# A change to a kernel

A Trainium2 kernel in raw Bass. Each change is traced through the code before it is run; then its result is given, and at the end why.

## The inputs

From the reference program:

~~~python
D_MODEL = 1024
BATCH = 1
SEQ = 256
DEPTH = 2
D_MIX = D_MODEL
SSD_INNER = D_MODEL // 2
SSD_HEAD_DIM = 64
SSD_HEADS = SSD_INNER // SSD_HEAD_DIM
SSD_GROUPS = 2
SSD_HEADS_PER_GROUP = SSD_HEADS // SSD_GROUPS
SSD_STATE = 64
SSD_CONV = 4
SSD_CHUNK = 128
SSD_CONV_DIM = SSD_INNER + 2 * SSD_GROUPS * SSD_STATE
DT_MIN = 0.001
DT_MAX = 0.1
MLA_HEADS = 4
MLA_Q_RANK = D_MODEL // 4
MLA_KV_RANK = D_MODEL // 8
MLA_NOPE = 64
MLA_ROPE = 32
MLA_V = 64
MLA_OUT = MLA_HEADS * MLA_V
MLA_SCALE = (MLA_NOPE + MLA_ROPE) ** -0.5
MLA_Q_BLOCK = 128
ROPE_THETA = 10000.0
GM_GROUPS = 4
GM_GROUP_DIM = 64
GM_WIDTH = GM_GROUPS * GM_GROUP_DIM
GM_CHUNK = 128
IN_SIZES = (SSD_INNER, SSD_INNER, SSD_GROUPS * SSD_STATE, SSD_GROUPS * SSD_STATE, SSD_HEADS,
            MLA_Q_RANK, MLA_KV_RANK, MLA_ROPE, GM_WIDTH, GM_WIDTH)
D_IN = sum(IN_SIZES)
D_FF = 2816
N_EXPERTS = 8
TOP_K = 2
DN_ALPHA = (2 * DEPTH) ** 0.25
DN_BETA = (8 * DEPTH) ** -0.25
LN_EPS = 1e-5
RMS_EPS = 1e-6
def setup_inputs(seed=0):
    out = dict(first_inputs(seed))
    for name, value in second_inputs(seed + 1).items():
        if name != "x":
            out[name + "_2"] = value
    return out
def setup_inputs(seed=0):
    import zlib
    import numpy as np
    out = dict(_drawn_inputs(seed))
    spreads = {}
    factors = {'ssd_conv_b': 3.813,
     'ssd_d': 4.956,
     'ssd_norm_w': 4.964,
     'mla_q_norm': 8.0,
     'mla_kv_norm': 8.0,
     'gm_ln_g': 8.0,
     'gm_ln_b': 8.0,
     'b_mod_2': 3.017,
     'norm_mix_2': 8.0,
     'moba_q_norm_2': 8.0,
     'moba_k_norm_2': 8.0,
     'moba_out_norm_2': 8.0,
     'diff_q_norm_2': 8.0,
     'diff_k_norm_2': 8.0,
     'diff_lambda_2': 4.617,
     'diff_subln_2': 8.0,
     'norm_ffn_2': 7.094}
    for name, (base, spread) in spreads.items():
        noise = np.random.default_rng([zlib.crc32(name.encode()), seed]).standard_normal(out[name].shape)
        drawn = base * np.exp(spread * noise) if base else spread * noise
        out[name] = __import__('jax').numpy.asarray(drawn.astype(out[name].dtype))
    for name, factor in factors.items():
        out[name] = (out[name] * factor).astype(out[name].dtype)
    return out
~~~

## The kernel

This version passes the check below. Parts that the changes do not touch are left out, as marked.

~~~python
from contextlib import ExitStack, nullcontext
import concourse.bass as bass
from concourse import mybir
F32 = mybir.dt.float32
I32 = mybir.dt.int32
F32R = mybir.dt.float32r
ALU = mybir.AluOpType
ACT = mybir.ActivationFunctionType
AXX = mybir.AxisListType.X
ALPHA = (2 * 2) ** 0.25
LAM_INIT = [0.2, 0.35550906759096926]
MLA_SCALE = 96 ** -0.5
# ... lines 13 to 17 left out
C_ID, C_TRI, C_MASK, C_SM, C_IOTA, C_ROPE, C_INV, C_ONE = 0, 128, 256, 640, 768, 896, 960, 968
# ... lines 19 to 30 left out
    def wait_ge(self, sem, value):
        return self
    def then_inc(self, sem, by):
        return self
# ... lines 35 to 53 left out
        before, self.held[b] = self.held[b], key
# ... lines 55 to 58 left out
def hybrid_kernel(nc, a, out):
    ctx = ExitStack()
    with ctx:
# ... lines 62 to 87 left out
        cols = sb("cols", [128, 8, 16])
# ... lines 89 to 96 left out
        small = sb("small", [128, 2, 24])
# ... lines 98 to 124 left out
        bank = [ctx.enter_context(nc.psum_tensor(f"bank{i}", [128, 512], F32)) for i in range(8)]
        Y = [bank[0:2], bank[2:4]]
# ... lines 127 to 136 left out
        ones = cst[:, C_ONE:C_ONE + 128]
# ... lines 138 to 164 left out
        ov1 = Y[0][0][:, :].rearrange("p (t h d) -> p t h d", t=2, h=4)
        GB = PT[:, 0:2048].rearrange("p (g t c) -> p g t c", g=2, t=2)
        VT = PT[:, 2048:4096].rearrange("p (t c) -> p t c", t=2)
        ov2 = [Y[0][t][:, :].rearrange("p (h d) -> p h d", h=8) for t in range(2)]
# ... lines 169 to 198 left out
                columns[name] = st[:, column[0]:column[0] + n]
                column[0] += n
            return columns[name]
        def bc(v, shape):
            return v.to_broadcast(shape)
        def acc_of(j):
            return acc[:, 1024 * j:1024 * j + 1024]
        ED = [[v.rearrange("p (h l) -> p h l", h=8) for v in pair] for pair in ((gate[1][:, :], gate[2][:, :]), (gate[0][:, :], gate[1][:, :]))]
        def sums_at(m, j):
            if m == 2 and j < 2:
# ... lines 209 to 215 stand in the diff
        def block(key, *parts):
            where[key] = len(plan)
            plan.append((key, parts))
        def kview(n, c):
            return lambda t: t[:, 0:n * c].rearrange("p (k c) -> p k c", k=n)
        def krows(w):
            return w.rearrange("(k p) c -> p k c", p=128)
        def mod_src(m):
            if m < 4:
                return a["ada_w"][m // 2, m % 2]
            return a["w_mod_2"][(m - 4) // 2, :, 3072 * (m % 2):3072 * (m % 2) + 3072]
        def mods(*which):
            return [(("mod", m, j, p), (kview(2, 1024), krows(mod_src(m)[256 * p:256 * p + 256, 1024 * j:1024 * j + 1024])))
                    for m, j in which for p in range(4)]
# ... lines 230 to 232 left out
        def rowblocks(key, w):
            return [((*key, i), (kview(2, 1024), krows(w[256 * i:256 * i + 256, :]))) for i in ((2, 3, 0, 1) if key[0] == "wout" else range(4))]
# ... lines 235 to 238 left out
        def ffn_blocks(*experts):
            res = []
            groups = [(x, g) for x in experts for g in range(6)]
            for G in range(len(groups) + 1):
                if G < len(groups):
                    (key, w1, w3, w2), g = groups[G]
                    for n, w in (("w1", w1), ("w3", w3)):
                        for k in halves_of(g):
                            if g < 5:
                                res.append(((*key, n, g, k), (kview(4, 512), krows(w[512 * k:512 * k + 512, 512 * g:512 * g + 512]))))
                            else:
                                res.append(((*key, n, g, k), (kview(8, 256), krows(w[:, 2560:2816]))))
                if G:
                    (key, w1, w3, w2), g = groups[G - 1]
                    for i in results_of(g):
                        res.append(((*key, "w2", i), (kview(2, 1024), krows(w2[256 * i:256 * i + 256, :]))))
            return res
        def weave(main, extra, lead=2, tail=1):
            res, e = [], 0
            for i, b in enumerate(main):
                res.append(b)
                upto = min(len(extra), max(0, -(-(i + 1 - lead) * len(extra) // (len(main) - lead - tail))))
                res += extra[e:upto]
                e = upto
            return res
        def put_blocks(blocks):
            for b in blocks:
                block(*b)
        first_mods, first_win = mods((0, 0), (0, 1)), win_blocks(0)
        put_blocks(first_mods + first_win[:1])
        own, next_ = mods((0, 2)), mods((1, 0), (1, 1))
        for i, n in enumerate((0, 1, 1, 1, 1, 2, 2)):
# ... lines 271 to 286 stand in the diff
        turn_of = {key: i for i, key in enumerate(split)}
        moe0, moe1 = turn_of["moe", 0, "w1", 0, 0], turn_of["moe", 7, "w2", 10]
        EARLY = 2
        STAGE = [("win", 0, 1280), ("ffn", 0, "w1", 0, 0), ("win", 1, 1280), ("moe", 0, "w1", 0, 0),
                 ("win2", 0, 0), ("ffn2", 0, "w1", 0, 0), ("win2", 1, 0), ("ffn2", 1, "w1", 0, 0)]
        END = [("wout", 0, 1), ("ffn", 0, "w2", 10), ("wout", 1, 1), ("moe", 0, "w1", 0, 0),
               ("wout2", 0, 3), ("ffn2", 0, "w2", 10), ("wout2", 1, 3), ("ffn2", 1, "w2", 10)]
        sums = {}
        TOGETHER = (1, 2, 3, 5, 6, 7)
        for m in range(8):
            for j in range(3):
                if (m, j) == (0, 2):
                    sums[turn_of["win", 0, 1024]] = [(0, 2)]
                    continue
                if m in TOGETHER and j < 2:
                    continue
                if j == 2 and m >= 6:
                    sums.setdefault(turn_of[("win2", 1, 2) if m == 6 else ("wout2", 1, 1)], []).append((m, j))
                    continue
                n = where["mod", m, j, 3]
                i = 2 + next((turn_of[k] for k, _ in plan[n:] if k in turn_of), len(split))
                while i < len(split) and (split[i][2] == "w3" or split[i][2] == "w1" and split[i][4] == 1):
                    i += 1
# ... lines 310 to 319 stand in the diff
                self.part = part
                self.prod, self.turn, self.small = (signal(f"{part}_{n}") for n in ("prod", "turn", "small"))
                self.hi, self.act = (signal(f"{part}_{n}") for n in ("hi", "act"))
                self.lo, self.vec = (signal(f"{part}_{n}") for n in ("lo", "vec"))
            def all(self):
                return self.prod, self.turn, self.small, self.hi, self.act, self.lo, self.vec
        main, many, few = Signals("main"), Signals("many"), Signals("few")
        s_acc, s_pool, s_drain = signal("acc"), signal("pool"), [signal("drain_" + e) for e in ("pe", "act", "dve")]
        s_ring = [signal(f"ring{i}", 16) for i in range(NS)]
        s_c2, s_cst, s_x, s_pa, s_pb, s_pd, s_sm, s_ang = (signal(n, 16) for n in ("c2", "cst", "x", "pa", "pb", "pd", "sm", "ang"))
# ... lines 330 to 335 left out
        def at(*name):
            if counting[0]:
                return main.act.sem, 0
            return when[name]
        def home(s, i):
            return s.part if moe0 + EARLY <= i <= moe1 else "main"
        def used_in(s, i):
            return s.part if moe0 <= i <= moe1 else "main"
        def use_of(s, key):
            return "use", "main" if key in WHOLE else used_in(s, turn_of[key]), key
        def tile_of(i):
            return ring_hi[i % NH], ring_lo[where[split[i]] % NS]
        def feeds(s, key):
            i = turn_of[key]
            return min(i + 2, moe1) if moe0 <= i <= moe1 else ahead(i)
        def buffers_before(key, g):
            if g >= 2:
                return key, g - 2
            return (("moe", key[1] - 1), g + 4) if key[0] == "moe" and key[1] else None
        def group_before(key, g):
            if g:
                return key, g - 1
            return (("moe", key[1] - 1), 5) if key[0] == "moe" and key[1] else None
        def ahead(i, look=2):
            for k in range(i + 2, i + look + 1):
                if k >= len(split) or (split[k][0:2] != split[i][0:2] and split[k][0] in ("win", "ffn", "win2", "ffn2", "moe")):
                    return min(k - 1, len(split) - 1)
            return min(i + look, len(split) - 1, moe0 + EARLY - 1 if i < moe0 else len(split))
        def tensor_program(pe):
# ... lines 365 to 383 left out
            def gemv(key):
                _, m, j, p = key
                w, ps = ring[where[key] % NS][:, :].rearrange("p (k c) -> p k c", k=2), Y[0][j]
                R.of_key["sum", m, j] = ps
                pe.wait_ge(*at("c silu"))
                pe.wait_ge(*at("arrived", where[key]))
                for k in range(2):
                    col = 2 * p + k + (0 if m < 4 else 8)
                    for i in range(8):
                        x = pe.matmul(ps[:, i:i + 1], w[:, k, 128 * i:128 * i + 128], csil[:, col:col + 1], start=p == 0 and k == 0 and i == 0, stop=False)
                x.then_inc(*main.prod(("mod used", m, j, p)))
            def first_gate(p):
                key = "mod", 0, 2, p
# ... lines 397 to 399 left out
                    for h in range(2):
                        psum2("gatesum", 0, h)
                pe.wait_ge(*at("arrived", where[key]))
                for k in range(2):
                    for h in range(2):
                        x = pe.matmul(R2.of("gatesum", 0, h)[:, :], bc(csil[:, 2 * p + k:2 * p + k + 1], [128, 128]), w[:, k, 512 * h:512 * h + 512],
                                      start=p == 0 and k == 0, stop=False)
                x.then_inc(*main.prod(("mod used", 0, 2, p)))
                if p == 3:
                    pe.wait_ge(*at("bias", 0, 2))
# ... lines 410 to 415 stand in the diff
                for i in range(8):
                    x = pe.matmul(ps[:, i:i + 1], v[:, 128 * i:128 * i + 128], ones[:, 0:1], start=False, stop=i == 7)
                x.then_inc(*main.small(("sum", 0, j)))
            def together(m):
                ps = psum("together", m)
                for j in range(2):
                    pe.wait_ge(*at("acc", m, j))
                    for i in range(8):
                        x = pe.matmul(ps[:, 8 * j + i:8 * j + i + 1], sums_at(m, j)[0][:, 128 * i:128 * i + 128], ones[:, 0:1], start=True, stop=True)
# ... lines 425 to 431 stand in the diff
                        ps = psum("sum", m, j)
                        pe.wait_ge(*at("acc", m, j))
                        for i in range(8):
                            x = pe.matmul(ps[:, i:i + 1], v[:, 128 * i:128 * i + 128], ones[:, 0:1], start=True, stop=True)
                        x.then_inc(*main.small(("sum", m, j)))
                    else:
                        pe.wait_ge(*at("acc", m, j))
                        for h in range(2):
                            ps = psum("gatesum", m, h)
                            x = pe.matmul(ps[:, :], ones, v[:, 512 * h:512 * h + 512], start=True, stop=True)
                            x.then_inc(*main.small(("gatesum", m, h), ("sum", m, j)))
# ... lines 443 to 464 left out
            def out_products(name, l, i, t, first, last):
                wh, wl = weights(main, name, l, i)
                for k in range(2):
                    kc, z = 2 * i + k, slice(128 * t, 128 * t + 128)
                    for h in range(2):
                        c = slice(1024 * k + 512 * h, 1024 * k + 512 * h + 512)
                        x = product(Y[t][h][:, :], hh[:, kc, z], yl[:, kc, z], wh[:, c], wl[:, c], first and k == 0, last and k == 1)
                return x
            def last_blocks(name, l, *blocks):
                for i in blocks:
                    summed(turn_of[name, l, i])
                for t in range(2):
                    for h in range(2):
                        for i in blocks:
# ... lines 479 to 481 left out
                            for k in range(2):
                                kc, z, c = 2 * i + k, slice(128 * t, 128 * t + 128), slice(1024 * k + 512 * h, 1024 * k + 512 * h + 512)
                                x = product(Y[t][h][:, :], hh[:, kc, z], yl[:, kc, z], wh[:, c], wl[:, c], False, i == blocks[-1] and k == 1)
                            if i == blocks[-1]:
                                x.then_inc(*main.prod(("Y", name, l, t, h), *([("use", "main", (name, l, i))] if t and h else [])))
# ... lines 487 to 499 left out
            def up(s, key, g, n, m, fresh):
                if n == "w1" and key[0] != "moe":
# ... lines 502 to 515 left out
            def down(s, key, i, tiles, y_free):
                if key[0] != "moe" and 0 in tiles:
# ... lines 518 to 523 left out
                for t in tiles:
                    if t == 0:
                        pe.wait_ge(*at(s.part, *key, "u", g, h))
                    for c in range(2):
                        j, z = 2 * h + c, slice(128 * t, 128 * t + 128)
                        for hf in range(2):
                            w = slice(1024 * c + 512 * hf, 1024 * c + 512 * hf + 512)
                            x = product(Y[t][hf][:, :], fuh[g % 2][:, j, z], ful[g % 2][:, j, z], wh[:, w], wl[:, w], i == 0 and c == 0, i == 10 and c == 1)
# ... lines 532 to 535 left out
            def last_down(s, key):
                for i in (9, 10):
                    if key[0] != "moe":
                        summed(turn_of[(*key, "w2", i)])
                for t in range(2):
                    for hf in range(2):
                        for i in (9, 10):
# ... lines 543 to 546 left out
                            for c in range(2):
                                w = slice(1024 * c + 512 * hf, 1024 * c + 512 * hf + 512)
                                j, z = 2 * h + c, slice(128 * t, 128 * t + 128)
                                x = product(Y[t][hf][:, :], fuh[g % 2][:, j, z], ful[g % 2][:, j, z], wh[:, w], wl[:, w], False, i == 10 and c == 1)
# ... lines 551 to 555 left out
            def attention(A, heads):
                n = len(heads)
                for i in range(n + 3):
# ... lines 559 to 565 left out
                    if 0 <= i - 3 < n:
# ... lines 567 to 578 left out
                        x.then_inc(*main.small((*A, "values", i - 3)))
                    if i < n:
                        for c, (q, k) in enumerate(heads[i]["qk"]):
# ... lines 582 to 587 left out
                            x.then_inc(*main.small((*A, "scores", i, c)))
                    yield
            def mixer1(l, m):
# ... lines 591 to 626 left out
                def latents_projected():
                    for t in range(2):
# ... lines 629 to 634 left out
                        x.then_inc(*main.small((*M, "q", t)))
                        ps = psum(*M, "kv", t)
                        x = pe.matmul(ps[:, :], latT[:, 2, 128 * t:128 * t + 128], wkv, start=True, stop=True)
                        x.then_inc(*main.small((*M, "kv", t)))
# ... lines 639 to 650 left out
                def decays():
# ... lines 652 to 655 left out
                    x = pe.matmul(ps[:, 16:24], ones, av_[:, 0, :], start=True, stop=True)
                    x.then_inc(*main.small((*M, "cs")))
                def contents():
                    for g in range(2):
# ... lines 660 to 665 left out
                        x.then_inc(*main.small((*M, "cb", g)))
                def differences(c):
                    for gg in range(2):
# ... lines 669 to 672 left out
                        x.then_inc(*main.small((*M, "ed", c, gg)))
# ... lines 674 to 684 left out
                def states():
# ... lines 686 to 690 left out
                    x.then_inc(*main.small((*M, "state")))
                def within_chunk(c):
# ... lines 693 to 696 left out
                    x.then_inc(*main.small((*M, "yd", c)))
                def across_chunks():
                    for g in range(2):
# ... lines 700 to 703 left out
                        x.then_inc(*main.small((*M, "yo", g)))
# ... lines 705 to 710 left out
                def spatial():
# ... lines 712 to 717 left out
                    x.then_inc(*main.small((*M, "gm")))
                def whole_block(i, y_free, first):
# ... lines 720 to 725 left out
                    for t in range(2):
                        for k in range(2):
                            for h in range(2):
                                c = 1024 * k + 512 * h
                                x = pe.matmul(Y[t][h][:, :], YT[:, 2 * i + k, 128 * t:128 * t + 128], w[:, c:c + 512], start=first and k == 0, stop=False)
# ... lines 731 to 776 left out
            def mixer2(l, m):
                M = ("m2", l)
                fresh = [True]
                def project(i):
                    summed(turn_of["win2", l, i])
                    wh, wl = weights(main, "win2", l, i)
# ... lines 783 to 791 left out
                    x.then_inc(*main.prod((*M, "proj", i), ("use", "main", ("win2", l, i))))
# ... lines 793 to 832 left out
                out_block("wout2", l, 0, [(*M, "moba read")], True)
# ... lines 834 to 836 left out
                out_block("wout2", l, 1, [], False)
# ... lines 838 to 841 left out
                last_blocks("wout2", l, 2, 3)
            def router():
# ... lines 844 to 849 left out
                x.then_inc(*main.small(("router",)))
# ... lines 851 to 859 left out
                for c, first in ((8, tri), (16, ones)):
                    pe.matmul(ps[:, c:c + 8], first, picked[:, 1, :], start=True, stop=False)
                    x = pe.matmul(ps[:, c:c + 8], ones, picked[:, 0, :], start=False, stop=True)
                x.then_inc(*main.small(("places",)))
            def gather_first(half):
# ... lines 865 to 871 left out
                x.then_inc(*main.small(("few", "gathered", 0, half)))
            def moe_all():
                y_free = {("moe", e): [("r", 2, t, h) if e == 0 else ("many", e - 1, "kept", t, h) for t in range(2) for h in range(2)] for e in range(8)}
                swiglu(many, [("moe", e) for e in range(8)], 3, y_free)
            def moe_picked():
                s = few
                def gather(p, q):
# ... lines 879 to 891 left out
                    x.then_inc(*s.small(("few", "gathered", p, q)))
# ... lines 893 to 904 left out
                def up(G, n):
                    e, g = divmod(G, 6)
                    ps, steps, c = psum("up", G, n), 8 // len(halves_of(g)), 256 * len(results_of(g))
                    for k in halves_of(g):
                        wh, wl = weights(s, "moe", e, n, g, k)
                        for q in range(steps):
# ... lines 911 to 914 left out
                            if kc == 3 and steps == 4:
                                x.then_inc(*s.prod(("use", "few", ("moe", e, n, g, k))))
                            if kc == 3 and n == "w1" and G:
                                turn(G - 1)
                    x.then_inc(*s.prod(("few", "up", G, n), ("use", "few", ("moe", e, n, g, k))))
                def down(G):
# ... lines 921 to 924 left out
                    for i in results_of(g):
                        wh, wl = weights(s, "moe", e, "w2", i)
                        pe.wait_ge(*at("few", "uT", G))
                        for c in range(2):
                            z = slice(512 * (G % 2) + 256 * (i % 2) + 128 * c, 512 * (G % 2) + 256 * (i % 2) + 128 * c + 128)
                            for h in range(2):
                                w = slice(1024 * c + 512 * h, 1024 * c + 512 * h + 512)
                                x = product(Y[e % 2][h][:, :], uhf[:, z], ulf[:, z], wh[:, w], wl[:, w], i == 0 and c == 0, i == 10 and c == 1)
                        x.then_inc(*s.prod(("few", "down", G), ("use", "few", ("moe", e, "w2", i))))
                def scatter(e, t):
                    for h in range(2):
# ... lines 936 to 941 left out
                        x.then_inc(*s.small(("few", "scattered", e, t, h)))
# ... lines 943 to 965 left out
            gemv(ON_PE[0])
            pe.wait_ge(*at("pD rows"))
            x = pe.transpose(Y[1][0][:, 0:80], prmD[0:80, :], ident[0:80, 0:80])
            x.then_inc(*main.turn(("pD turned",)))
            to_features(("h", 0), XN, [[("xn", 0, 0)], [("xn", 0, 1)]])
            gemv(ON_PE[1])
# ... lines 972 to 974 left out
            x = pe.transpose(Y[1][1][:, 0:82], prmA[0:82, :], ident[0:82, 0:82])
# ... lines 976 to 978 left out
            x = pe.transpose(Y[1][0][:, 0:36], prmB[0:36, :], ident[0:36, 0:36])
# ... lines 980 to 998 left out
            with pe.If(n > 128):
                moe_all()
                for z in (many.prod, many.turn, many.small):
                    pe.wait_ge(*z.last())
            R.i, R.held = state[0], list(state[1])
            with pe.Else():
                moe_picked()
                for z in (few.prod, few.turn, few.small):
                    pe.wait_ge(*z.last())
            pe.drain().then_inc(*s_drain[0](("drained", 0)))
            R.held = [None] * 4
            for e in range(3):
                pe.wait_ge(*at("drained", e))
            for l in range(2):
                m = 4 + 2 * l
# ... lines 1014 to 1020 stand in the diff
                together(m + 1)
                to_features(("h", m + 1), XN, [[("n", m + 1, 0)], [("n", m + 1, 1)]])
                swiglu(main, [("ffn2", l)], m + 1, {("ffn2", l): [("r", m, t, h) for t in range(2) for h in range(2)]})
                summed((m + 1, "end"))
        def mla_heads(l):
            M = ("m1", l)
            return [dict(qk=[(qTm[:, h, :], kTm[:, h, :])], v=lambda t, h=h: Vtok[:, t, h, :], out=lambda t, h=h: ov1[:, t, h, :],
                         w=[(*M, nm, hp) for nm in ("qT", "kT") for hp in range(2)] if h == 0 else [], wv=[]) for h in range(4)]
        def qk(gi, h):
# ... lines 1030 to 1041 left out
        def sums_of(A, i, c):
            if A[-1] == "diff":
                return stat(2, *A, "sum", i, c)
            n = 4 if A[-1] == "mla" else 8
            return stat(2 * n, *A, "sums").rearrange("p (t h) -> p t h", t=2)[:, :, i]
        def scalar_program(act):
            done, roots = [0], {}
            def high_halves(s, upto):
                while done[0] <= upto:
                    i = done[0]
                    n = where[split[i]]
                    act.wait_ge(*at("arrived", n))
                    if i >= NH:
                        j = i - NH
                        if moe0 <= j <= moe1 < i:
                            act.wait_ge(*at("drained", 0))
                        else:
                            act.wait_ge(*at("use", used_in(s, j), split[j]))
                    z = 1344 if split[i][0] == "win" and split[i][2] == 2048 else SLOT
# ... lines 1061 to 1065 left out
            def summed(place):
                for m, j in sums.get(place, []):
                    if j == 2:
                        for h in range(2):
                            act.wait_ge(*at("gatesum", m, h))
                            if h == 0 and m >= NG:
                                act.wait_ge(*at("r", m - NG, 1, 1))
                            ps = R2.of("gatesum", 0, h) if m == 0 else R.of("gatesum", m, h)
                            act.activation(gate[m % NG][:, 512 * h:512 * h + 512], ps[:, :], ACT.Identity, bias=(ones[:, 0:1] if m < 4 else 0.0)).then_inc(
                                *main.act(("gate", m, h), ("free", "gatesum", m, h)))
            def roots_next():
                if "roots" in roots:
                    act.wait_ge(*roots["roots"])
                act.activation(warm[:, :], ones[:, 0:1], ACT.Sqrt).then_inc(*main.act())
                roots["roots"] = main.act.last()
            def together(m):
                if m in TOGETHER:
                    act.wait_ge(*at("sum", m, 1))
# ... lines 1084 to 1099 left out
            def modulated(m):
                for odd in (1, 3):
                    act.wait_ge(*at("h", m, "turned", odd))
                    if odd == 1:
                        act.wait_ge(*at("cols", m, 1))
                    ps = R.of("h", m, odd)
                    for i in range(2):
                        kc = 2 * odd + i
                        x = act.activation(hT[:, kc, :], ps[:, 256 * i:256 * i + 256], ACT.Identity, bias=cols[:, m, kc:kc + 1], scale=cols[:, m, 8 + kc:9 + kc])
# ... lines 1109 to 1125 left out
            def swiglu(s, *keys):
                groups = [(key, g) for key in keys for g in range(6)]
                for G, (key, g) in enumerate(groups):
                    if key[0] != "moe":
# ... lines 1130 to 1150 left out
            def result_block(s, key, i):
                if key[0] != "moe":
                    summed(turn_of[(*key, "w2", i)])
                high_halves(s, feeds(s, (*key, "w2", i)))
            def attention(A, heads, scale):
                n = len(heads)
                for i in range(n + 3):
# ... lines 1158 to 1166 left out
                    if i < n:
                        qks = heads[i]["qk"]
                        for c in range(len(qks)):
# ... lines 1170 to 1172 left out
                            act.activation(S[:, 0:128], S[:, 0:128], ACT.Exp, bias=mx[:, 0:1], scale=scale, accum_out=ssum[:, 0:1])
                            act.activation(S[:, 128:384], S[:, 128:384], ACT.Exp, bias=mx[:, 1:2], scale=scale, accum_out=ssum[:, 1:2]).then_inc(
                                *main.act((*A, "exp", i, c)))
                    yield
            def mixer1(l, m):
# ... lines 1178 to 1188 left out
                def feature_block(c0):
# ... lines 1190 to 1201 left out
                    for k in (ch, ch + 1):
                        act.activation(xv[:, k, :], xc[:, k, 0:256], ACT.Identity, bias=pA[:, pc + 24 + k:pc + 25 + k], scale=pA[:, pc + k:pc + k + 1]).then_inc(
# ... lines 1204 to 1255 left out
                def time_steps():
# ... lines 1257 to 1259 left out
                    act.activation(dt_, u_, ACT.Ln, bias=ones[:, 0:1]).then_inc(*main.act((*M, "ln")))
                    act.activation(sstat[:, 80:88], small[:, l, 8:16], ACT.Exp).then_inc(*main.act((*M, "rate")))
# ... lines 1262 to 1330 left out
            def mixer2(l, m):
                M = ("m2", l)
                def project(i, dst, *waits):
                    summed(turn_of["win2", l, i])
                    high_halves(main, ahead(turn_of["win2", l, i]))
# ... lines 1336 to 1400 left out
                summed(turn_of["wout2", l, 0])
                high_halves(main, ahead(turn_of["wout2", l, 0]))
# ... lines 1403 to 1405 left out
                summed(turn_of["wout2", l, 1])
                high_halves(main, ahead(turn_of["wout2", l, 1]))
# ... lines 1408 to 1412 left out
                for i in range(2, 4):
                    summed(turn_of["wout2", l, i])
                    high_halves(main, ahead(turn_of["wout2", l, i]))
            def first_rows():
                act.wait_ge(*at("few", "gathered", 0, 0))
                for k in range(4):
                    x = act.activation(hg[0][:, k, :], R.of("gather", 0, 0)[:, 128 * k:128 * k + 128], ACT.Identity, bias=cols[:, 3, k:k + 1], scale=cols[:, 3, 8 + k:9 + k])
# ... lines 1420 to 1426 left out
            def moe_all():
                swiglu(many, *[("moe", e) for e in range(8)])
            def moe_picked():
                s = few
                def rows_of(p, q, es):
                    ps = R.of("gather", p, q)
                    act.wait_ge(*at("few", "gathered", p, q))
                    for n, e in enumerate(es):
                        if e >= 3:
                            act.wait_ge(*at("few", "up", 6 * (e - 3) + 5, "w3"))
                        for k in range(2):
                            kc = 2 * q + k
                            x = act.activation(hg[e % 3][:, kc, :], ps[:, 256 * k + 128 * n:256 * k + 128 * n + 128], ACT.Identity, bias=cols[:, 3, kc:kc + 1], scale=cols[:, 3, 8 + kc:9 + kc])
# ... lines 1440 to 1450 left out
                def results(e):
# ... lines 1452 to 1454 left out
                    for h in range(2):
                        z = slice(512 * h, 512 * h + 512)
                        act.activation(yh[:, z], Y[e % 2][h][:, :], ACT.Copy).then_inc(*s.act(("few", "yh", e, h)))
# ... lines 1458 to 1463 left out
                def group(G):
                    e, g = divmod(G, 6)
                    p, c = e // 2 + 1, 256 * len(results_of(g))
                    high_halves(s, feeds(s, ("moe", e, "w1", g, 0)))
                    if G:
                        turn(G - 1)
                    high_halves(s, feeds(s, ("moe", e, "w1", g, halves_of(g)[-1])))
# ... lines 1471 to 1487 left out
                    high_halves(s, feeds(s, ("moe", e, "w3", g, 0)))
                    if g == 4 and e % 2 == 0:
                        rows_of(p, 1, experts_of(p))
                    high_halves(s, feeds(s, ("moe", e, "w3", g, halves_of(g)[-1])))
                    if g == 4 and e % 2 == 0:
                        high_rows(e + 1, 0)
                def down(G):
                    e, g = divmod(G, 6)
                    for i in results_of(g):
                        high_halves(s, feeds(s, ("moe", e, "w2", i)))
# ... lines 1498 to 1567 left out
            high_halves(main, moe1 + 1)
# ... lines 1569 to 1579 left out
        def vector_program(dve):
            vec = main.vec
            done, mods_left = [0], [key for key, _ in plan if key[0] == "mod" and key not in ON_PE]
# ... lines 1583 to 1585 left out
            def gemv(key):
                _, m, j, p = key
                w, v = ring[where[key] % NS][:, :].rearrange("p (k c) -> p k c", k=2), sums_at(m, j)[0]
                if key == begins[m, j]:
                    dve.wait_ge(*at("bias", m, j))
                    if m == 0 and j == 0:
                        dve.wait_ge(*at("c silu"))
                dve.wait_ge(*at("arrived", where[key]))
                for k in range(2):
                    col = 2 * p + k + (0 if m < 4 else 8)
                    if key != begins[m, j] or k:
                        dve.wait_ge(*s_acc.last())
                    x = dve.scalar_tensor_tensor(v, w[:, k, :], csil[:, col:col + 1], v, ALU.mult, ALU.add)
                    x.then_inc(*s_acc(("mod used", m, j, p), ("acc", m, j)))
            def first_columns(j):
                dve.wait_ge(*at("sum", 0, j))
                ps = Y[0][j]
                if j == 0:
                    dve.tensor_copy(cols[:, 0, 0:8], ps[:, 0:8]).then_inc(*vec(("cols", 0, 0)))
# ... lines 1605 to 1607 left out
                dve.tensor_tensor(cols[:, 0, 0:8], cols[:, 0, 0:8], lnc[:, :], ALU.add)
                dve.scalar_tensor_tensor(cols[:, 0, 8:16], ps[:, 0:8], 1.0, pD[:, 0:8], ALU.add, ALU.mult).then_inc(*vec(("cols", 0, 1)))
            def summed(place):
                for m, j in sums.get(place, []):
                    while ("mod", m, j, 3) in mods_left:
                        gemv(mods_left.pop(0))
                    if m == 0 and j < 2:
                        first_columns(j)
                        continue
                    if j == 2:
                        continue
                    dve.wait_ge(*at("sum", m, j))
                    columns_of(m, j, R.of("sum", m, j))
                    main.vec.when["free", "sum", m, j] = main.vec.last()
            def together(m):
                for j in range(2):
                    while ("mod", m, j, 3) in mods_left:
                        gemv(mods_left.pop(0))
# ... lines 1626 to 1628 left out
            def columns_of(m, j, ps):
                if j == 0:
                    x = dve.tensor_copy(cols[:, m, 0:8], ps[:, 0:8])
                elif m < 4:
                    dve.wait_ge(*at("pD"))
                    dve.scalar_tensor_tensor(lnc[:, :], ps[:, 0:8], 1.0, pD[:, 16 * m + 8:16 * m + 16], ALU.add, ALU.mult).then_inc(*vec())
                    settled()
                    dve.tensor_tensor(cols[:, m, 0:8], cols[:, m, 0:8], lnc[:, :], ALU.add)
                    x = dve.scalar_tensor_tensor(cols[:, m, 8:16], ps[:, 0:8], 1.0, pD[:, 16 * m:16 * m + 8], ALU.add, ALU.mult)
                else:
# ... lines 1639 to 1645 stand in the diff
                    n = where[split[i]]
                    while mods_left and where[mods_left[0]] < n:
                        gemv(mods_left.pop(0))
                    z = 1344 if split[i][0] == "win" and split[i][2] == 2048 else SLOT
                    dve.wait_ge(*at("hi", home(s, i), i))
                    hi = ring_hi[i % NH][:, 0:z].bitcast(F32)
                    dve.tensor_tensor(ring_lo[n % NS][:, 0:z], ring[n % NS][:, 0:z], hi, ALU.subtract).then_inc(*s.lo(("lo", home(s, i), i)))
                    done[0] += 1
            def rstd(name, ss, n, eps):
                settled()
# ... lines 1656 to 1692 left out
            def modulated(m):
                for kk in (0, 2):
                    dve.wait_ge(*at("h", m, "turned", kk))
                    dve.wait_ge(*at("cols", m, 1))
                    ps = R.of("h", m, kk)
                    for i in range(2):
                        kc = 2 * kk + i
                        x = dve.tensor_scalar(hT[:, kc, :], ps[:, 256 * i:256 * i + 256], cols[:, m, 8 + kc:9 + kc], cols[:, m, kc:kc + 1], ALU.mult, ALU.add)
# ... lines 1701 to 1746 left out
            def sums_in(t, h):
                return Y[t][h][:, :]
            def swiglu(s, *keys):
                groups = [(key, g) for key in keys for g in range(6)]
                for G, (key, g) in enumerate(groups):
                    if key[0] != "moe":
# ... lines 1753 to 1774 left out
                    if key[0] == "moe" and g == 0 and key[1]:
                        kept(key[1] - 1)
                result_block(s, key, 10)
                if key[0] == "moe":
                    kept(7)
            def result_block(s, key, i):
                if key[0] != "moe":
                    summed(turn_of[(*key, "w2", i)])
                low_halves(s, feeds(s, (*key, "w2", i)))
            def kept(e):
                for t in range(2):
                    for h in range(2):
                        dve.wait_ge(*at("many", "moe", e, "result", t, h) if e == 7 else at("many", "moe", e, "down", 10, t))
                        c, sc = slice(512 * h, 512 * h + 512), comb[:, t, e:e + 1]
                        if e == 0:
                            x = dve.tensor_scalar(YK[:, t, c], Y[t][h][:, :], sc, None, ALU.mult)
                        else:
                            dve.wait_ge(*at("many", e - 1, "kept", t, h))
                            x = dve.scalar_tensor_tensor(YK[:, t, c], Y[t][h][:, :], sc, YK[:, t, c], ALU.mult, ALU.add)
# ... lines 1794 to 1837 left out
            def mixer1(l, m):
# ... lines 1839 to 1885 left out
                def time_steps():
                    if l == 0:
                        dve.wait_ge(*at("small"))
                    dve.wait_ge(*at(*M, "p1", 1280))
                    dve.tensor_tensor(v1_, P1[:, :, 0:8], bc(small[:, l, 0:8].unsqueeze(1), [128, 2, 8]), ALU.add).then_inc(*vec())
# ... lines 1891 to 1975 left out
                def skipped_inputs():
                    for c in range(2):
                        x = dve.tensor_tensor(heads_of(xtok[:, c, :]), heads_of(xtok[:, c, :]), bc(small[:, l, 16:24].unsqueeze(2), [128, 8, 64]), ALU.mult)
# ... lines 1979 to 2051 left out
            def mixer2(l, m):
# ... lines 2053 to 2103 left out
                block("win2", 0)
                block("win2", 1)
                sums_of_squares(0)
                normed(0)
                block("win2", 2)
                block("win2", 3)
                sums_of_squares(1)
                normed(1)
                block("win2", 4)
                turn_group(0)
                block("win2", 5)
# ... lines 2115 to 2117 left out
                block("win2", 6)
                next(moba)
                next(moba)
                block("win2", 7)
# ... lines 2122 to 2125 left out
                block("win2", 8)
                next(moba)
                next(moba)
                block("win2", 9)
# ... lines 2130 to 2133 left out
                block("win2", 10)
# ... lines 2135 to 2139 left out
                block("win2", 11)
                turn_group(3)
                mixed(M, range(2), "wout2", l, evac)
                diff = attention((*M, "diff"), diff_heads(l), 0.125)
                next(diff)
                block("wout2", 0)
# ... lines 2146 to 2148 left out
                block("wout2", 1)
# ... lines 2150 to 2155 left out
                mixed(M, range(2, 4), "wout2", l, evac)
                block("wout2", 2)
                block("wout2", 3)
# ... lines 2159 to 2209 left out
            def first_rows():
                dve.wait_ge(*at("few", "gathered", 0, 1))
                for k in range(4):
                    x = dve.tensor_scalar(hg[0][:, 4 + k, :], R.of("gather", 0, 1)[:, 128 * k:128 * k + 128], cols[:, 3, 12 + k:13 + k], cols[:, 3, 4 + k:5 + k], ALU.mult, ALU.add)
# ... lines 2214 to 2219 left out
            def moe_all():
                layer_rows(3, YK, (0,), many)
                swiglu(many, *[("moe", e) for e in range(8)])
# ... lines 2223 to 2225 left out
            def moe_picked():
# ... lines 2227 to 2236 left out
                def rows_of(p, q, es):
                    dve.wait_ge(*at("few", "gathered", p, q))
                    ps = R.of("gather", p, q)
                    for n, e in enumerate(es):
                        if e >= 3:
                            dve.wait_ge(*at("few", "up", 6 * (e - 3) + 5, "w3"))
                        for k in range(2):
                            kc = 2 * q + k
                            x = dve.tensor_scalar(hg[e % 3][:, kc, :], ps[:, 256 * k + 128 * n:256 * k + 128 * n + 128], cols[:, 3, 8 + kc:9 + kc], cols[:, 3, kc:kc + 1], ALU.mult, ALU.add)
# ... lines 2246 to 2250 left out
                def results(e):
                    for h in range(2):
                        z = slice(512 * h, 512 * h + 512)
                        dve.wait_ge(*at("few", "yh", e, h))
                        dve.tensor_tensor(ylo[:, z], Y[e % 2][h][:, :], yh[:, z].bitcast(F32), ALU.subtract).then_inc(*s.vec(("few", "y", e, h)))
# ... lines 2256 to 2261 left out
                def group(G):
                    e, g = divmod(G, 6)
                    p, c = e // 2 + 1, 256 * len(results_of(g))
                    low_halves(s, feeds(s, ("moe", e, "w1", g, 0)))
# ... lines 2266 to 2271 left out
                    low_halves(s, feeds(s, ("moe", e, "w1", g, halves_of(g)[-1])))
# ... lines 2273 to 2282 left out
                    low_halves(s, feeds(s, ("moe", e, "w3", g, 0)))
                    low_halves(s, feeds(s, ("moe", e, "w3", g, halves_of(g)[-1])))
# ... lines 2285 to 2296 left out
                def down(G, after):
                    e, g = divmod(G, 6)
                    for i in results_of(g):
                        low_halves(s, feeds(s, ("moe", e, "w2", i)))
# ... lines 2301 to 2344 left out
            for _ in range(3):
                gemv(mods_left.pop(0))
            parameters("pD", pD, Y[1][0][:, 0:80])
            for _ in range(3):
                gemv(mods_left.pop(0))
# ... lines 2350 to 2353 left out
            parameters("pA", pA, Y[1][1][:, 0:82])
            parameters("pB", pB, Y[1][0][:, 0:36])
            mixer1(0, 0)
            summed((0, "end"))
            boundary(0, sums_in, lambda t, h: [("Y", "wout", 0, t, h)])
# ... lines 2359 to 2370 left out
            boundary(2, sums_in, lambda t, h: [("Y", "wout", 1, t, h)])
# ... lines 2372 to 2400 left out
            for l in range(2):
# ... lines 2402 to 2404 left out
                else:
# ... lines 2406 to 2408 left out
                    low_halves(main, moe1 + 1)
# ... lines 2410 to 2413 left out
                rms_boundary(m, sums_in, lambda t, h: [("Y", "wout2", l, t, h)])
# ... lines 2415 to 2423 left out
        def gpsimd_program(pool):
            def row(dst, src, landed):
                pool.dma_start(dst, src.partition_broadcast(128)).then_inc(*landed)
            def bias(m, *js):
                for j in js:
                    v, before = sums_at(m, j)
                    if before:
                        pool.wait_ge(*at("sum", *before))
                    elif m:
                        pool.wait_ge(*at("Y", "wout" if m == 2 else "wout2", 0, 1, 1))
                    landed = s_bias["own" if m not in (2, 6) or m == 2 and j == 2 else "yt" if m == 2 else "qk", j]
                    pool.memset(v, 0.0).then_inc(*s_pool())
                    pool.wait_ge(*s_pool.last())
                    src = a["ada_b"][m // 2, m % 2] if m < 4 else a["b_mod_2"][(m - 4) // 2, 3072 * (m % 2):3072 * (m % 2) + 3072]
                    pool.dma_start(v[0:1, :], src[1024 * j:1024 * j + 1024].rearrange("(o n) -> o n", o=1)).then_inc(*landed(("bias", m, j)))
# ... lines 2439 to 2449 left out
            def edges(l):
                if l:
                    pool.wait_ge(*at("sum", 2, 1))
# ... lines 2453 to 2501 left out
            def after_mixer1(l):
# ... lines 2503 to 2505 left out
                pool.wait_ge(*at("Y", "wout", l, 1, 1))
                ln_rows(2 * l + 2, YTr if l else rows1, a["post_ln_g"][l, 1], a["post_ln_b"][l, 1])
            bias(0, 0, 1, 2)
# ... lines 2509 to 2513 left out
            pool.wait_ge(*at("arrived", where["mod", 0, 1, 3]))
            ln_rows(0, rows1, a["ln0_g"], a["ln0_b"])
            for l in range(2):
                row(small[:, l, 0:8], a["ssd_dt_bias"][l], s_sm())
                row(small[:, l, 8:16], a["ssd_a_log"][l], s_sm())
                row(small[:, l, 16:24], a["ssd_d"][l], s_sm())
                for j, nm in enumerate(("moba_q_norm_2", "moba_k_norm_2", "diff_q_norm_2", "diff_k_norm_2")):
                    row(nrm[:, l, j, :], a[nm][l], s_sm())
            pool.dma_start(rtr[:, :, :], krows(a["moe_router"][0])).then_inc(*s_sm(("small",), ("router rows",)))
            spatial_rows(0)
            latent_weights(0)
            bias(1, 0, 1)
            edges(0)
            lambdas()
            pool.wait_ge(*at("m1", 0, "kv", 1))
            latent_weights(1)
            bias(1, 2)
            for t in range(2):
                pool.wait_ge(*at("m1", 0, "gv", t))
# ... lines 2533 to 2544 stand in the diff
        def sync_program(sp):
            def load(s, n):
                key, parts = plan[n]
                if n >= NS:
                    old = plan[n - NS][0]
                    if old[0] == "mod":
                        sp.wait_ge(*at("mod used", *old[1:]))
                    else:
                        sp.wait_ge(*at(*use_of(s, old)))
                for view, src in parts:
                    sp.dma_start(view(ring[n % NS]), src).then_inc(*s_ring[n % NS](("arrived", n)))
            first, last = where["moe", 0, "w1", 0, 0] + NS, where["moe", 7, "w2", 10] + NS
# ... lines 2557 to 2617 left out
_INS = ["x", "c", "ln0_g", "ln0_b", "ada_w", "ada_b", "post_ln_g", "post_ln_b", "w_in", "ssd_conv_w", "ssd_conv_b",
        "ssd_dt_bias", "ssd_a_log", "ssd_d", "ssd_norm_w", "mla_q_norm", "mla_w_qb", "mla_kv_norm", "mla_w_kvb",
        "gm_ln_g", "gm_ln_b", "gm_w_s", "gm_b_s", "w_out", "ffn_w1", "ffn_w3", "ffn_w2", "moe_router", "moe_w1",
        "moe_w3", "moe_w2", "c_2", "positions_2", "w_mod_2", "b_mod_2", "norm_mix_2", "w_in_2", "moba_q_norm_2",
        "moba_k_norm_2", "moba_out_norm_2", "diff_q_norm_2", "diff_k_norm_2", "diff_lambda_2", "diff_subln_2",
        "w_out_2", "norm_ffn_2", "w_gate_2", "w_up_2", "w_down_2"]
# ... lines 2624 to 2657 left out
~~~

## The check

Each version is built for the chip and then run in the instruction-level simulator with its race detector on. The run must end, and the outputs must be finite and agree with the reference within bounds. A version can fail by a data race, a semaphore race, a deadlock, NaN or inf, wrong values, a read of memory that it has not written, or a refusal by the build. The simulator fills memory that was never written with NaN and refuses most reads of bytes that still belong to an earlier tile.

## Change 1, to the kernel above

~~~diff
--- before.py
+++ after.py
@@ -209,7 +209,7 @@
                 return YTf[:, 1024 * j:1024 * j + 1024], None
             if m == 6:
                 return QKf[:, 1024 * j:1024 * j + 1024], None
-            order = [0, 1, 4, 3, 5, 7] if j < 2 else [0, 1, 2, 3, 4, 5, 7]
+            order = [[0, 1, 3, 4, 5, 7], [0, 1, 4, 3, 5, 7], [0, 1, 2, 3, 4, 5, 7]][j]
             i = order.index(m)
             return acc_of(j), (order[i - 1], j) if i else None
         plan, where = [], {}
@@ -271,16 +271,16 @@
             put_blocks(first_win[1 + i:2 + i] + own[i:i + 1] + next_[:n])
             next_ = next_[n:]
         put_blocks(first_win[8:] + rowblocks(("wout", 0), a["w_out"][0]))
-        ON_PE = [("mod", 0, 0, 0), ("mod", 0, 1, 0)] + [("mod", 0, 2, p) for p in range(4)]
+        ON_PE = [("mod", 0, 0, 0), ("mod", 0, 1, 0)] + [("mod", m, j, p) for m, j in ((0, 2), (4, 0)) for p in range(4)]
         WHOLE = [("wout", l, i) for l in range(2) for i in (2, 3)]
         put_blocks(weave(ffn_blocks((("ffn", 0), a["ffn_w1"][0], a["ffn_w3"][0], a["ffn_w2"][0])),
-                         mods((1, 2), (4, 0), (4, 1), (2, 0), (2, 1), (2, 2), (3, 0), (3, 1))))
+                         mods((1, 2), (4, 1), (2, 0), (2, 1), (2, 2), (3, 0), (3, 1))))
         put_blocks(weave(win_blocks(1) + rowblocks(("wout", 1), a["w_out"][1]), mods((3, 2))))
-        put_blocks(weave(ffn_blocks(*[(("moe", x), a["moe_w1"][0, x], a["moe_w3"][0, x], a["moe_w2"][0, x]) for x in range(8)]), mods((4, 2)), 6, 6))
-        IN_MOE = [(4, 2)]
+        put_blocks(ffn_blocks(*[(("moe", x), a["moe_w1"][0, x], a["moe_w3"][0, x], a["moe_w2"][0, x]) for x in range(8)]))
+        put_blocks(mods((4, 0)))
         for l in range(2):
             win2 = [(("win2", l, i), (kview(8, 256), krows(a["w_in_2"][l][:, 256 * i:256 * i + 256]))) for i in range(12)]
-            put_blocks(weave(win2, mods((5, 0), (5, 1)) if l == 0 else []) + rowblocks(("wout2", l), a["w_out_2"][l]))
+            put_blocks(weave(win2, mods((4, 2), (5, 0), (5, 1)) if l == 0 else []) + rowblocks(("wout2", l), a["w_out_2"][l]))
             put_blocks(weave(ffn_blocks((("ffn2", l), a["w_gate_2"][l], a["w_up_2"][l], a["w_down_2"][l])),
                              mods((5, 2), (6, 0), (6, 1), (6, 2), (7, 0), (7, 1), (7, 2)) if l == 0 else []))
         split = [key for key, _ in plan if key[0] != "mod" and key not in WHOLE]
@@ -310,10 +310,10 @@
                 need, place = turn_of[STAGE[m]], (m, "start")
                 if j == 2:
                     need, place = turn_of[END[m]], (m, "end")
-                if m == 4 or (m == 3 and j == 2):
+                if (m, j) in ((4, 1), (3, 2)):
                     need, place = moe0, (3, "router")
-                if (m, j) in IN_MOE:
-                    i, need = moe1 + 4, len(split)
+                if (m, j) == (4, 0):
+                    i, need = len(split), 0
                 sums.setdefault(i if i < need else place, []).append((m, j))
         class Signals:
             def __init__(self, part):
@@ -410,6 +410,11 @@
                     for h in range(2):
                         x = pe.matmul(R2.of("gatesum", 0, h)[:, :], ones, acc_of(2)[:, 512 * h:512 * h + 512], start=False, stop=True)
                         x.then_inc(*main.small(("gatesum", 0, h), ("sum", 0, 2)))
+            def bias_sum(m, j):
+                pe.wait_ge(*at("bias", m, j))
+                for i in range(8):
+                    x = pe.matmul(Y[0][j][:, i:i + 1], acc_of(j)[:, 128 * i:128 * i + 128], ones[:, 0:1], start=False, stop=i == 7)
+                x.then_inc(*main.small(("sum", m, j)))
             def first_sum(j):
                 ps, v = Y[0][j], acc_of(j)
                 pe.wait_ge(*at("acc", 0, j))
@@ -425,7 +430,7 @@
                 x.then_inc(*main.small(("sum", m, 0), ("sum", m, 1)))
             def summed(place):
                 for m, j in sums.get(place, []):
-                    if (m, j) == (0, 2):
+                    if (m, j) in ((0, 2), (4, 0)):
                         continue
                     v = sums_at(m, j)[0]
                     if j < 2:
@@ -1014,7 +1019,9 @@
                 if l:
                     together(m)
                 else:
-                    summed((m, "start"))
+                    for p in range(4):
+                        gemv(("mod", 4, 0, p))
+                    bias_sum(4, 0)
                 to_features(("h", m), XN, [[("n", m, 0)], [("n", m, 1)]])
                 mixer2(l, m)
                 summed((m, "end"))
@@ -1639,7 +1646,7 @@
                     c = 18 * ((m - 4) // 2) + 8 * (m % 2)
                     dve.wait_ge(*at("pB"))
                     x = dve.scalar_tensor_tensor(cols[:, m, 8:16], ps[:, 0:8], 1.0, pB[:, c:c + 8], ALU.add, ALU.mult)
-                x.then_inc(*vec(("cols", m, j)))
+                x.then_inc(*vec(("cols", m, j), *([("cols", 4, 1)] if (m, j) == (4, 0) else [])))
             def low_halves(s, upto):
                 while done[0] <= upto:
                     i = done[0]
@@ -2533,12 +2540,12 @@
             pool.wait_ge(*at("m1", 0, "ws turned"))
             spatial_rows(1)
             after_mixer1(0)
-            bias(4, 0, 1)
+            bias(4, 1)
             bias(2, 0, 1, 2)
             bias(3, 0, 1, 2)
             edges(1)
             after_mixer1(1)
-            bias(4, 2)
+            bias(4, 0, 2)
             bias(5, 0, 1, 2)
             bias(6, 0, 1, 2)
             bias(7, 0, 1, 2)
~~~

### Trace

**Step 1. Hunks.**
- `sums_at`: `order` becomes per `j`. For j=0, 3 now precedes 4. This touches `acc_of(0)` and who waits for whom.
- Plan: the four (4,0) blocks join `ON_PE` and sit after the MoE. (4,2) moves into the win2 weave, (4,1) stays in ffn 0.
- Placement: (4,1) and (3,2) keep the router fallback, (4,0) is forced to `(4, "start")`, and `IN_MOE` goes.
- PE: new `bias_sum`, a skip in `summed`, and four `gemv` plus `bias_sum` before `to_features(("h", 4))`.
- DVE: the increment of `cols 4 0` also carries the name `("cols", 4, 1)`.
- Pool: `bias(4, 1)` early, `bias(4, 0, 2)` late.

**Step 2. acc_of(0), all owners.** The order is 0, 1, 3, 4, 5, 7. Pool issues bias 1, then 3 (waits `sum 1 0`), 4 (waits `sum 3 0`), 5 (waits `sum 4 0`), 7 (waits `sum 5 0`). Issue order on Pool agrees with the list. `sum 3 0` is incremented by the last matmul of `together(3)`, after all reads of both accumulators. The memset for 4 therefore follows the last read of 3. The DMA of the bias row waits `s_pool.last()`, so the row lands on completed zeros.

**Step 3. acc_of(1) and acc_of(2).** j=1 keeps 0, 1, 4, 3, 5, 7. Pool issues 4 early, then 3, which waits `sum 4 1`, then 5, which waits `sum 3 1`. j=2 is 0, 1, 2, 3, 4, 5, 7, and the calls come in that order. Could Pool block before a bias that DVE needs? `bias(3, 1)` waits `sum 4 1`. The (4,1) blocks are extras 4 to 7 of 28 in ffn 0, and (3,1) are extras 24 to 27. PE reaches the first sum long before DVE needs the second bias. `bias(5, 0)` and `bias(5, 1)` are issued before `bias(5, 2)` waits on `sum 4 2`. No cycle appears.

**Step 4. Bias semaphore "own", 0.** The (4,0) DMA raises it after `sum 3 0`, which needs DVE's gemvs of (3,0), which waited for the previous bias. The (5,0) DMA is issued after `sum 4 0`, which PE raises only after `pe.wait_ge(*at("bias", m, j))`. At most one DMA is in flight on that semaphore, so no partial count of 16 is shared.

**Step 5. Is the PE sum numerically whole?** `gemv` uses `start=p == 0 and k == 0 and i == 0`. At p=0, k=0, i=0 the bits of the whole bank in those quadrants are cleared and column 0 is written. Columns 1 to 7 find clear bits and overwrite. At k=1 and p=1..3 all eight columns find set bits and add; the Trainium skill's PSUM page gives exactly this rule. `col = 2 * p + k + 8` for m=4 runs 8 to 15, the same half that DVE uses. `bias_sum` has start=False, contracts zeros plus row 0 against ones, and adds the bias once. All four K pieces of 256 rows are covered, 1024 in total. No other matmul comes between them into `Y[0][0]`.

**Step 6. Does DVE also add these blocks?** `mods_left` drops every key in `ON_PE`, so it does not. `while ("mod", m, j, 3) in mods_left` is then false for (4,0). No `acc 4 0` is ever raised; PE waits `bias 4 0` instead, and `summed` skips the pair before its `acc` wait.

**Step 7. Which bank does DVE read?** `gemv` stores `R.of_key["sum", m, j] = ps`, with ps = `Y[0][0]`, and DVE reads `R.of("sum", m, j)`. The name matches. `sum 4 0` is raised on the last matmul of `bias_sum`, an engine instruction, and matmuls complete in order.

**Step 8. Earlier users of Y[0][0].** The MoE reads it on DVE in `kept`, and on ACT and DVE in `results`. PE waits `drained` for all three engines before the gemvs. Reads of Y after the branch would lie in left-out lines; `kept` puts the full path's rows in `YK`.

**Step 9. Later users.** `ov2` and the wout2 sums write `Y[0][0]`. Their inputs come from the win2 projections, which need `hT`. `modulated` produces `hT` after the `cols 4 1` wait, whose value now lies at the `cols 4 0` instruction. DVE's read of the bank is therefore complete before any later PE write.

**Step 10. The aliased name.** (4,1) writes `cols[:, 4, 8:16]` early, and (4,0) now writes 0:8 later. Without the alias, ACT's wait would cover only the scale half. With the later registration the name takes the larger `vec` count, as `("acc", m, j)` is also registered repeatedly. For m≥4 the j=1 branch does not read 0:8, so the reversed order is harmless.

**Step 11. Placement of (4,0).** `i, need = len(split), 0` gives place `(4, "start")`. ACT skips j<2. DVE must call `summed((4, "start"))` before modulating; that call is in left-out lines near 2402 to 2408. PE's replaced call for that place is printed, which suggests the matching DVE one.

**Step 12. Ring slots.** The four blocks follow `moe 7 w2 10`. Loads that replace them wait `mod used 4 0 p`, raised on `main.prod` after the branch. The branch bound `where["moe", 7, "w2", 10] + NS` still ends at the last replaced MoE block. The gemvs wait for arrival, with no dependence on win2.

**Step 13. (4,2) in win2.** The weave gives `ceil((i - 1) * 12 / 9)`: i=2 gives 2, i=3 gives 3, i=4 gives 4. The last (4,2) block follows win2 4, so the sum goes to win2 0 block 7, before END `wout2 0 3`. At i=10 all twelve are placed. There PE takes two rotating banks amid moba attention, and ACT waits `gatesum 4 h` at the head of `project(7)`. Could a bank be freed only after that ACT wait? ACT's `project` calls `summed` before the rest of its body, so frees from earlier ACT steps stand ahead of it. The exact attention interleaving on PE and ACT is left out. DVE runs gemv (4,2,3) in `low_halves` for win2 5, ahead of block 7. ACT's gate write waits `r 1 1 1`, which covers the residual's reads of gate[1] for m=1.

**Step 14. Operands.** `bias_sum` takes fp32 `acc` and `ones` from SBUF into a PSUM column, like `first_sum`. No allocation grows.

**Step 15. Weighing.** No certain fault was found. The riskiest new access is PE writing `Y[0][0]` after the MoE; it is closed before by the `drained` waits and after by the aliased `cols 4 1`. The remaining doubts are the gate sum during attention (a possible hang), the unseen DVE call, and any unseen loop over `ON_PE`. The forecast is a pass.

Verdict before the run: it passes the check (chance of passing: 77 in 100).

### Result

The version passed the check. It also gave the right result on a Trainium2 chip.

## Why change 1 passed

A near version failed with a data race:

~~~text
RaceCondition: Single-core race (core 0)
READ(cols) without proper synchronization with prior op WRITE(cols) which is DVE instruction #1114, but this READ is only synchronized with DVE instructions through #1112.
Prior Instruction I-9390 : DVE TensorCopy wait:S[s_main_small]>=69 out=[dt.float32@cols_set+64:[[128, 128], [1, 8]]] in=[dt.float32@bank0_set:[[512, 128], [1, 8]]]  update:S[s_main_vec]++1
[cut]
~~~

From that version to this one:

~~~diff
--- before.py
+++ after.py
@@ -1647,5 +1647,5 @@
                     dve.wait_ge(*at("pB"))
                     x = dve.scalar_tensor_tensor(cols[:, m, 8:16], ps[:, 0:8], 1.0, pB[:, c:c + 8], ALU.add, ALU.mult)
-                x.then_inc(*vec(("cols", m, j)))
+                x.then_inc(*vec(("cols", m, j), *([("cols", 4, 1)] if (m, j) == (4, 0) else [])))
             def low_halves(s, upto):
                 while done[0] <= upto:
~~~

The weakest place is the first use of `cols[:, 4, :]`. `modulated` on DVE waits only for `at("cols", m, 1)`, and on ACT it does so before `bias=cols[:, m, kc:kc + 1], scale=cols[:, m, 8 + kc:9 + kc]`. That one name covered both halves while j=1 was written last. Now (4,1) is summed first and (4,0) is summed on PE after the MoE, so the `dve.tensor_copy(cols[:, m, 0:8], ps[:, 0:8])` comes later than the count under that name. The added `("cols", 4, 1)` moves the name to the copy's increment.

The near version lacked only this. Its message names that copy: a DVE TensorCopy from bank0 into cols+64 (m=4, 16 per row) as instruction #1114, with a reader synchronized only through #1112. The reader is not named; likely a `modulated` instruction taking its bias.

The sum itself holds. `start=p == 0 and k == 0 and i == 0` clears the bank's bits once, so by the PSUM page later columns overwrite and later pieces add. `bias_sum` adds the bias row once with `start=False`. The `drained` waits precede these writes.

The deciding rule, from the message and the code: a reader's wait must reach the last write it reads. The chip run gave the right result; the near version on a chip: not run.

The trace in hindsight. The forecast was right. Step 10 decided it: without the alias the wait reaches only the scale half, which the near version's race confirms. Recounted and agreeing: 28 extras in ffn 0, ceil((i - 1) * 12 / 9) giving 2, 3, 4 and then 12 at i=10, and the sum at win2 0 block 7. Step 11 rested on an unprinted DVE call; the near message shows that copy being issued. Step 13 rested on unprinted attention interleaving and on `NG`, whose value is not printed; the pass settles that no hang arises. Step 8 left unseen reads of Y open; no race was reported.

To carry over. When two results that share one wait name swap their order of production, check that the name is attached to the increment of whichever write now comes last, for every engine that waits on it.
